# A change to a kernel

A Trainium2 kernel in raw Bass. Each change is traced through the code before it is run; then its result is given, and at the end why.

## The inputs

From the reference program:

~~~python
D_MODEL = 1024
BATCH = 1
SEQ = 1024
DEPTH = 2
DEC_BATCH = 8
DEC_SEQ = 1
PAST_LEN = 2048
PAGE_SIZE = 128
HEAD_DIM = 64
CONV_WIDTH = 256
CONV_K = 3
MLA_HEADS = 8
Q_RANK = 256
KV_RANK = 128
QK_NOPE = 64
QK_ROPE = 32
V_DIM = 64
ROPE_THETA = 10000.0
Q_BLOCK = 128
MLSTM_HEADS = 4
MLSTM_DH = 64
MLSTM_WIDTH = MLSTM_HEADS * MLSTM_DH
MLSTM_CHUNK = 64
MIX_WIDTH = CONV_WIDTH + MLA_HEADS * V_DIM + MLSTM_WIDTH
N_MIX_HEADS = MIX_WIDTH // HEAD_DIM
N_IN = 3 * CONV_WIDTH + Q_RANK + KV_RANK + QK_ROPE + 4 * MLSTM_WIDTH + 2 * MLSTM_HEADS
N_GROUPS = 4
EXPERTS_PER_GROUP = 8
N_EXPERTS = N_GROUPS * EXPERTS_PER_GROUP
TOP_K = 2
D_EXPERT = 256
MOE_BLOCK = 128
D_PLE = 256
DN_ALPHA = (2 * DEPTH) ** 0.25
DN_BETA = (8 * DEPTH) ** -0.25
LN_EPS = 1e-5
RMS_EPS = 1e-6
kernel_name = "hymba_conv_mla_mlstm_hmoe_step"
~~~

The reference program's inputs, by name, type and shape:

~~~text
x_prompt: float32 [1, 1024, 1024]
x_sample: float32 [8, 1, 1024]
cache_ckv: float32 [2, 160, 128, 128]
cache_krope: float32 [2, 160, 128, 32]
state_conv: float32 [2, 8, 2, 256]
state_mlstm_C: float32 [2, 8, 4, 64, 64]
state_mlstm_n: float32 [2, 8, 4, 64]
state_mlstm_m: float32 [2, 8, 4]
page_table: int32 [8, 16]
p_prompt: float32 [2, 1, 1024, 256]
p_sample: float32 [2, 8, 1, 256]
ln0_g: float32 [1024]
ln0_b: float32 [1024]
w_in: float32 [2, 1024, 2216]
conv_w: float32 [2, 3, 256]
q_norm_g: float32 [2, 256]
w_uq: float32 [2, 256, 768]
kv_norm_g: float32 [2, 128]
w_ukv: float32 [2, 128, 1024]
mlstm_gate_b: float32 [2, 8]
mix_norm_g: float32 [2, 1024]
w_out: float32 [2, 1024, 1024]
ln1_g: float32 [2, 1024]
ln1_b: float32 [2, 1024]
w_group: float32 [2, 1024, 4]
b_group: float32 [2, 4]
w_expert: float32 [2, 1024, 32]
b_expert: float32 [2, 32]
e_gate: float32 [2, 32, 1024, 256]
e_up: float32 [2, 32, 1024, 256]
e_down: float32 [2, 32, 256, 1024]
w_pe: float32 [2, 256, 1024]
w_pg: float32 [2, 1024, 1024]
ln2_g: float32 [2, 1024]
ln2_b: float32 [2, 1024]
~~~

## The kernel

This version passes the check below. Parts that the changes do not touch are left out, as marked.

~~~python
from contextlib import ExitStack, nullcontext
import concourse.bass as bass
from concourse import mybir
F32 = mybir.dt.float32
I32 = mybir.dt.int32
ALU = mybir.AluOpType
ACT = mybir.ActivationFunctionType
AX = mybir.AxisListType
ds = bass.ds
P = 128
D = 1024
KC = D // P
SEQ, DECB, PAST = 1024, 8, 2048
DEPTH = 2
TP = SEQ // P
NT = TP + 1
# ... lines 17 to 19 left out
CONVW, QR, KVR, ROPE, NOPE, VD = 256, 256, 128, 32, 64, 64
H, QK = 8, 96
HALF = ROPE // 2
# ... lines 23 to 31 left out
LN_EPS, RMS_EPS = 1e-5, 1e-6
SCALE = float(QK) ** -0.5
# ... lines 34 to 36 left out
XROWS = 2 * (SEQ + DECB) + P
def tile_turns(eng, tiles=NT):
    with eng.Fori(0, tiles // 2) as r:
# ... lines 40 to 43 left out
class Steps:
    def __init__(self, eng, sem, turn, steps):
        self.eng, self.sem, self.base, self.steps, self.n = eng, sem, turn * steps, steps, 0
    def did(self, ins):
        self.n += 1
        ins.then_inc(self.sem, 1)
    def wait(self):
        self.eng.wait_ge(self.sem, self.base + self.n)
# ... lines 52 to 69 stand in the diff
        return [self.sem(f"{name}{i}") for i in range(2)]
    def __exit__(self, *exc):
        if exc[0] is None and self.sems:
            nums = sorted(self.sems)
            firsts = [n for n in nums if n - 1 not in nums]
            for lo in firsts:
                hi = lo
                while hi + 1 in nums:
                    hi += 1
                self.nc.all_engine_barrier(sems_to_clear=range(lo, hi + 1))
        return self.ctx.__exit__(*exc)
def rows(t, n=P):
    return ds(t * P, n)
def of_layer(ap, layer):
    inner = "abcd"[:len(ap.shape) - 1]
    return ap[ds(layer, 1)].rearrange(f"l {' '.join(inner)} -> (l {inner[0]}) {' '.join(inner[1:])}")
def row_of_layer(ap, layer):
    return ap[ds(layer, 1), :].broadcast_to([P, ap.shape[1]])
def layer_norm_steps(dve, st, x, stats, mv, rstd_in, hold):
    st.did(dve.bn_stats(stats[:, 0, :], x[:, 0:512]))
    st.did(dve.bn_stats(stats[:, 1, :], x[:, 512:1024]))
    st.wait()
    dve.memset(hold, 0.0)
    st.did(dve.bn_aggr(mv, stats[:, :, :]))
    st.wait()
    st.did(dve.tensor_scalar(rstd_in, mv[:, 1:2], LN_EPS, None, ALU.add))
LX = KVR
class PagedCache:
# ... lines 98 to 105 left out
    def load(self, eng, d, layer, first, count, phase):
        n_phys = d["cache_ckv"].shape[1]
        with eng.Fori(0, count) as p:
# ... lines 109 to 115 left out
R_SLOTS = 3
# ... lines 117 to 121 left out
def stream_and_project(nc, d, layer, ident):
    w_tok, row = d["sb_weight"], d["sb_row"]
    entry = layer is None
    following = 0 if entry else (layer + 1) % DEPTH
    assert NT % R_SLOTS == 0
    with Phase(nc) as ph:
        name = "en" if entry else "co"
# ... lines 129 to 131 left out
        g = ph.sb(f"{name}_g", [P, D])
        b = ph.sb(f"{name}_b", [P, D])
        base = ph.sb(f"{name}_base", [P, R_SLOTS, D])
        o = ph.sb(f"{name}_o", [P, R_SLOTS, D])
        stats = ph.sb(f"{name}_stats", [P, 2, 6])
        mv = ph.sb(f"{name}_mv", [P, 2, 2])
        ve = ph.sb(f"{name}_ve", [P, 2])
        sd = ph.sb(f"{name}_sd", [P, 2])
        rs = ph.sb(f"{name}_rs", [P, 2])
        shift = ph.sb(f"{name}_shift", [P, 2])
        hold = ph.sb(f"{name}_hold", [1, 1])
        if entry:
            zero = ph.sb("en_zero", [P, N_IN])
            zero_stored = d["sw"]["zero_stored"]
        else:
            r1 = ph.sb("co_r1", [P, R_SLOTS, D])
            r2 = ph.sb("co_r2", [P, R_SLOTS, D])
            gathered = [d["sw"][f"gathered{i}"] for i in range(R_SLOTS)]
        tp = [ph.ps(f"{name}_tp{i}", [P, 4, P]) for i in range(2)]
        zp = [ph.ps(f"{name}_zp{i}", [P, 512]) for i in range(NZ)]
        gains, z_stored = ph.sem("gains"), ph.sem2("z_stored")
        loaded, stored = ([ph.sem(f"{n}{i}") for i in range(R_SLOTS)] for n in ("loaded", "stored"))
        w_loaded = [ph.sem(f"w_loaded{n}") for n in range(NZ)]
        free, var_ready, sqrt_done, a_steps, b_steps, o_ready, zeroed, scale_ready, gained = (
# ... lines 156 to 162 stand in the diff
                def load(t):
                    if t >= R_SLOTS:
                        sp.wait_ge(free, t - R_SLOTS + 1)
                    sp.dma_start(base[:, t % R_SLOTS, :], d["x_all" if entry else "BASE"][rows(t)]).then_inc(loaded[t % R_SLOTS], 16)
                def load_w(n):
# ... lines 168 to 170 left out
                for buf, which in ((g, "g"), (b, "b")):
                    src = d[f"ln0_{which}"].partition_broadcast(P) if entry else row_of_layer(d[f"ln2_{which}"], layer)
                    sp.dma_start(buf[:, :], src).then_inc(gains, 16)
# ... lines 174 to 199 left out
            @block.gpsimd
            def _(pool):
                if entry:
                    pool.memset(zero[:, :], 0.0).then_inc(zeroed, 1)
                    pool.wait_ge(zeroed, 1)
                    pool.dma_start(d["Z"][0:PAD], zero[0:PAD, :]).then_inc(zero_stored, 16)
                    pool.dma_start(d["XR"][XROWS - P:XROWS], zero[:, 0:D]).then_inc(zero_stored, 16)
                    pool.dma_start(d["YR"][XROWS - P:XROWS], zero[:, 0:D]).then_inc(zero_stored, 16)
                    pool.dma_start(d["Y"][SEQ:ROWS], zero[:, 0:D]).then_inc(zero_stored, 16)
# ... lines 209 to 211 left out
                def gather(t):
# ... lines 213 to 215 left out
                    if t == TP:
                        pool.memset(r1[:, s, :], 0.0).then_inc(zeroed, 1)
                        pool.memset(r2[:, s, :], 0.0).then_inc(zeroed, 1)
                        pool.wait_ge(zeroed, 2)
                    for k, r in ((0, r1), (1, r2)):
                        pool.indirect_dma_start(r[0:m, s, :], None, d["YR"], bass.IndirectOffsetOnAxis(ap=row[0:m, k, t:t + 1], axis=0),
                                                bounds_check=XROWS - P - 1, oob_is_err=True).then_inc(gathered[s], 16)
# ... lines 223 to 225 left out
            def _(pe):
                def transposes(t):
                    pe.wait_ge(o_ready, t + 1)
                    if t >= 1:
                        pe.wait_ge(xT_ready, 2 * t)
                    for c in range(KC):
                        last = pe.transpose(tp[c // 4][:, c % 4, :], o[:, t % R_SLOTS, c::KC], ident[:, :])
                        if c % 4 == 3:
                            last.then_inc(tp_done, 1)
# ... lines 235 to 261 left out
            def _(act):
                def root(t):
                    if t < NT:
                        act.wait_ge(var_ready, t + 1)
                        act.activation(sd[:, t % 2:t % 2 + 1], ve[:, t % 2:t % 2 + 1], ACT.Sqrt).then_inc(sqrt_done, 1)
                def normalise(t):
                    if t < NT:
                        s, k = t % R_SLOTS, t % 2
                        act.wait_ge(scale_ready, t + 1)
                        if t >= R_SLOTS:
                            act.wait_ge(stored[s], 16 * (t // R_SLOTS))
                        act.activation(o[:, s, :], base[:, s, :], ACT.Identity, bias=shift[:, k:k + 1], scale=rs[:, k:k + 1]).then_inc(free, 1)
                def store(t):
                    if t < NT:
                        act.wait_ge(o_ready, t + 1)
                        act.dma_start(d["y_all"][rows(t)], o[:, t % R_SLOTS, :]).then_inc(stored[t % R_SLOTS], 16)
                def copy_transposes(t):
                    for n in range(2):
                        act.wait_ge(tp_done, 2 * t + n + 1)
                        act.activation(xT[:, t % 2, 4 * n:4 * n + 4, :], tp[n][:, :, :], ACT.Copy).then_inc(xT_ready, 1)
# ... lines 282 to 308 left out
            def _(dve):
                def sum_and_variance(t):
                    s, r = t % R_SLOTS, t // R_SLOTS
                    st = Steps(dve, a_steps, t, 4 if entry else 6)
                    dve.wait_ge(loaded[s], 16 * (r + 1))
                    acc = base[:, s, :]
                    if not entry:
                        dve.wait_ge(gathered[s], 32 * (NT // R_SLOTS) * layer + 32 * (r + 1))
                        for k, rk in ((0, r1), (1, r2)):
                            st.did(dve.scalar_tensor_tensor(acc, rk[:, s, :], w_tok[:, k, t:t + 1], acc, ALU.mult, ALU.add))
                            st.wait()
                    layer_norm_steps(dve, st, acc, stats, mv[:, t % 2, :], ve[:, t % 2:t % 2 + 1], hold[:, :])
                    st.wait()
                    dve.sem_inc(var_ready, 1)
                    st.end()
                def scale(t):
                    k = t % 2
                    st = Steps(dve, b_steps, t, 1)
                    dve.wait_ge(sqrt_done, t + 1)
                    st.did(dve.reciprocal(rs[:, k:k + 1], sd[:, k:k + 1]))
                    st.wait()
                    dve.scalar_tensor_tensor(shift[:, k:k + 1], mv[:, k, 0:1], -1.0, rs[:, k:k + 1], ALU.mult, ALU.mult).then_inc(scale_ready, 1)
                    st.end()
                def gain(t):
                    s = t % R_SLOTS
                    dve.wait_ge(free, t + 1)
                    if t == 0:
                        dve.wait_ge(gains, 32)
                    dve.tensor_tensor(o[:, s, :], o[:, s, :], g[:, :], ALU.mult).then_inc(gained, 1)
                    dve.wait_ge(gained, t + 1)
                    dve.tensor_tensor(o[:, s, :], o[:, s, :], b[:, :], ALU.add).then_inc(o_ready, 1)
# ... lines 340 to 355 left out
def mla_prepare(nc, d, layer, ident, cache):
    with Phase(nc) as ph:
# ... lines 358 to 368 left out
        sd = ph.sb("mp_sd", [P, 2])
        rs = ph.sb("mp_rs", [P, 2])
# ... lines 371 to 380 left out
        tp = ph.ps("mp_tp", [P, 4, P])
# ... lines 382 to 388 left out
        w_split, lat_ready, tp_done = ph.sem("w_split"), ph.sem("lat_ready"), ph.sem("tp_done")
# ... lines 390 to 393 left out
        with nc.Block() as block:
            @block.sync
            def _(sp):
                sp.dma_start(zq[:, 0, :], d["Z"][PAD:PAD + P, C_Q:C_Q + MLA_COLS]).then_inc(z_first, 16)
                sp.dma_start(gq[:, :], row_of_layer(d["q_norm_g"], layer)).then_inc(g_loaded, 16)
                sp.dma_start(gkv[:, :], row_of_layer(d["kv_norm_g"], layer)).then_inc(g_loaded, 16)
                sp.dma_start(trig[:, :, :], d["c_trig"].rearrange("(t p) n -> p t n", p=P)).then_inc(g_loaded, 16)
                sp.dma_start(wuq[:, :, :], of_layer(d["w_uq"], layer).rearrange("(k p) n -> p k n", k=2)).then_inc(w_loaded, 16)
                sp.dma_start(wukv[:, :, :].rearrange("p h n -> p (h n)"), of_layer(d["w_ukv"], layer)).then_inc(w_loaded, 16)
                sp.dma_start(cache.table[:, :], d["page_table"]).then_inc(cache.table_loaded, 16)
                sp.dma_start(zq[:, 1:, :], d["Z"][PAD + P:PAD + ROWS, C_Q:C_Q + MLA_COLS].rearrange("(t p) n -> p t n", p=P)).then_inc(z_loaded, 16)
                sp.wait_ge(cache.table_loaded, 16)
                cache.load(sp, d, layer, 0, cache.COUNTS[0], 0)
# ... lines 407 to 409 left out
            def _(act):
# ... lines 411 to 417 left out
                def queries_out(t, s, r):
# ... lines 419 to 423 left out
                    act.dma_start(d["QT"][:, :, rows(t)].rearrange("h p n -> p h n"), qT[:, s]).then_inc(q_stored[s], 16)
                def turn(t, s, r, first, last_tile):
# ... lines 426 to 429 left out
                    for n in range(2):
                        act.wait_ge(q_done, 2 * t + n + 1)
                        act.activation(q[:, 4 * n:4 * n + 4, :], qp[n][:, :, :], ACT.Copy).then_inc(q_copied, 1)
                    act.wait_ge(kv_done, 2 * t + 2)
                    act.wait_ge(kv_stored[s], 16 * (3 * r + 1))
                    act.activation(v[:, s, :], vp[:, :], ACT.Copy).then_inc(v_ready, 1)
                    act.wait_ge(kT_ready, 3 * t + 4)
                    act.dma_start(d["KT"][:, :, rows(t)].rearrange("h p n -> p h n"), kT[:, s]).then_inc(kv_stored[s], 16)
                    act.wait_ge(v_ready, t + 2)
                    act.dma_start(d["V"][rows(t)], v[:, s, :]).then_inc(kv_stored[s], 16)
                    act.dma_start(of_layer(d["ckv_all"], layer)[rows(t)], ckvn[:, s, :]).then_inc(kv_stored[s], 16)
                    act.dma_start(of_layer(d["krope_all"], layer)[rows(t)], kpad[:, s, NOPE:]).then_inc(c_stored[s], 16)
# ... lines 442 to 448 left out
                act.activation(wuk[:, :, :], wukv[:, :, 0:NOPE], ACT.Copy).then_inc(w_split, 1)
                act.activation(wuv[:, :, :], wukv[:, :, NOPE:], ACT.Copy).then_inc(w_split, 1)
# ... lines 451 to 458 left out
            def _(dve):
# ... lines 460 to 484 left out
                def turn(t, s, r, first, last_tile):
                    st = Steps(dve, r_steps, t, ROTATE_STEPS)
                    dve.wait_ge(tp_done, t + 1)
                    dve.tensor_copy(cT[:, s, :, :], tp[:, 0:3, :]).then_inc(cT_ready, 1)
# ... lines 489 to 518 left out
            @block.tensor
            def _(pe):
# ... lines 521 to 526 left out
                def turn(t, s, r, first, last_tile):
                    pe.wait_ge(lat_ready, t + 1)
                    for c in range(2):
                        pe.transpose(tp[:, c, :], cqn[:, c * P:(c + 1) * P], ident[:, :])
                    pe.transpose(tp[:, 2, :], ckvn[:, s, :], ident[:, :])
                    pe.transpose(tp[0:QK, 3, :], kpad[:, s, :], ident[:, :]).then_inc(tp_done, 1)
# ... lines 533 to 548 left out
                skewed_turns(pe, turn)
                queries(NT - 1)
PAIRS = H // 2
AT_ORDER = [(7, 0), (6, 1), (5, 2), (4, 3)]
AT_AHEAD = 3
# ... lines 554 to 571 stand in the diff
    order = {n: i for i, n in enumerate(n for n in range(len(units)) if finished(n))}
    with Phase(nc) as ph:
        qT = ph.sb("at_qT", [QK, 2, 2, SEQ])
        kT = ph.sb("at_kT", [QK, 2, 2, SEQ])
        v = ph.sb("at_v", [P, 2, TP, 2 * VD])
        mask = ph.sb("at_mask", [P, P])
        wide = [[ph.sb(f"at_{name}{s}{size}", [P, 4 * (2 - size), P]) for s in range(2)] for name in ("p", "pT") for size in range(2)]
        probs, pT = wide[0:2], wide[2:4]
        mx = ph.sb("at_mx", [P, 4])
        nmx = ph.sb("at_nmx", [P, 4])
        total = ph.sb("at_total", [P, 4])
        inv = ph.sb("at_inv", [P, 2, 2, 2])
        oT = ph.sb("at_oT", [P, 2, P])
# ... lines 585 to 595 stand in the diff
        cwr = ph.sb("cv_wr", [P, 3, CONVW])
        cch = ph.sb("cv_cch", [P, 3, 2 * CONVW])
        cb = ph.sb("cv_b", [P, CONVW])
        u = ph.sb("cv_u", [P, 3, CONVW])
        yc = ph.sb("cv_y", [P, CONVW])
# ... lines 601 to 603 left out
        with nc.Block() as block:
            @block.sync
            def _(sp):
                sp.dma_start(mask[:, :], d["c_causal"]).then_inc(mask_loaded, 16)
                for j in range(PAIRS):
                    if j >= 2:
                        sp.wait_ge(o_done, 8 * (j - 1))
                    sp.dma_start(qT[:, j % 2], d["QT"][2 * j:2 * j + 2, :, 0:SEQ].rearrange("h p n -> p h n")).then_inc(loaded[j % 2], 16)
                    sp.dma_start(kT[:, j % 2], d["KT"][2 * j:2 * j + 2, :, 0:SEQ].rearrange("h p n -> p h n")).then_inc(loaded[j % 2], 16)
                    sp.dma_start(v[:, j % 2], d["V"][0:SEQ, 2 * j * VD:(2 * j + 2) * VD].rearrange("(b p) n -> p b n", p=P)).then_inc(loaded[j % 2], 16)
                    if j:
                        cache.load(sp, d, layer, cache.COUNTS[0] + 14 * (j - 1), 14 if j < PAIRS - 1 else 28, 1)
            @block.tensor
            def _(pe):
                def scores(n):
                    j, s, qb = units[n]
                    pe.wait_ge(loaded[j % 2], 48 * (j // 2 + 1))
                    before = n - (2 if small(n) else 4)
                    if before >= 0:
                        pe.wait_ge(p_ready, before + 1)
                    keys = (qb + 1) * P
                    for c in range(0, keys, 512):
                        last = pe.matmul(scores_of(n)[:, c:min(c + 512, keys)], qT[:, j % 2, s, qb * P:(qb + 1) * P],
                                         kT[:, j % 2, s, c:min(c + 512, keys)], start=True, stop=True)
                    last.then_inc(s_done, 1)
                def transposes(n):
                    pe.wait_ge(p_ready, n + 1)
                    for e, k, blocks in turned.of_unit[n]:
                        if k:
                            pe.wait_ge(copied[e], k)
                        for kb in blocks:
                            last = pe.transpose(tp[e][:, kb % 4, :], probs[small(n)][units[n][1]][:, kb, :], ident[:, :])
                        last.then_inc(tp_done[e], 1)
                def weighted(n):
                    j, _, qb = units[n]
                    for m in (n - 2, n):
                        for e, k, _ in turned.of_unit[m]:
# ... lines 641 to 668 stand in the diff
                dve.wait_ge(mask_loaded, 16)
                def maximum(n):
                    qb, k = units[n][2], n % 4
                    out = scores_of(n)
                    dve.wait_ge(s_done, n + 1)
                    diag = out[:, qb * P:(qb + 1) * P]
                    st.did(dve.tensor_tensor(diag, diag, mask[:, :], ALU.add))
                    st.wait()
                    st.did(dve.tensor_reduce(mx[:, k:k + 1], out[:, 0:(qb + 1) * P], AX.X, ALU.max))
                    st.wait()
                    dve.tensor_scalar(nmx[:, k:k + 1], mx[:, k:k + 1], -SCALE, None, ALU.mult).then_inc(mx_ready, 1)
                def copies(n):
                    for e, k, blocks in turned.of_unit[n]:
                        if e == 0:
                            dve.wait_ge(tp_done[0], k + 1)
                            dve.tensor_copy(pT[small(n)][units[n][1]][:, blocks[0]:blocks[-1] + 1, :],
                                            tp[0][:, blocks[0] % 4:blocks[-1] % 4 + 1, :]).then_inc(copied[0], 1)
                def normalised(n):
# ... lines 687 to 695 stand in the diff
                    if n < len(units):
                        copies(n)
# ... lines 698 to 707 stand in the diff
                    _, s, qb = units[n]
                    k = n % 4
                    act.wait_ge(mx_ready, n + 1)
                    act.activation(probs[small(n)][s][:, 0:qb + 1, :].rearrange("p b n -> p (b n)"), scores_of(n)[:, 0:(qb + 1) * P], ACT.Exp,
                                   bias=nmx[:, k:k + 1], scale=SCALE, accum_out=total[:, k:k + 1]).then_inc(p_ready, 1)
                def copies(n):
                    for e, k, blocks in turned.of_unit[n]:
                        if e == 1:
                            act.wait_ge(tp_done[1], k + 1)
                            act.activation(pT[small(n)][units[n][1]][:, blocks[0]:blocks[-1] + 1, :],
# ... lines 718 to 726 stand in the diff
                    exponentials(n)
# ... lines 728 to 737 stand in the diff
                for s in range(2):
                    act.wait_ge(y_stored[s], 16 * PAIRS // 2)
            @block.gpsimd
            def _(pool):
                IN_ALL = 64 * TP + 48
                pool.dma_start(cwr[:, :, :].rearrange("p k n -> p (k n)"),
                               d["conv_w"].rearrange("l k n -> l (k n)")[ds(layer, 1), :].broadcast_to([P, 3 * CONVW])).then_inc(cv_w, 16)
# ... lines 745 to 755 left out
                with pool.Fori(0, TP) as t:
# ... lines 757 to 766 left out
                    pool.dma_start(d["Y"][rows(t), 0:CONVW], yc[:, :]).then_inc(cv_out, 16)
# ... lines 768 to 778 left out
                st.base = 9 * TP
# ... lines 780 to 789 left out
def mlstm_prompt(nc, d, layer, ident, cache, sample):
    with Phase(nc) as ph:
# ... lines 792 to 836 left out
        v_steps, x_free, scaled, tp_done = ph.sem("v_steps"), ph.sem("x_free"), ph.sem("scaled"), ph.sem("tp_done")
        qT_ready, kT_ready, a_done, e_ready = ph.sem("qT_ready"), ph.sem("kT_ready"), ph.sem("a_done"), ph.sem("e_ready")
        d_ready, s_ready, n_done, u_done = ph.sem("d_ready"), ph.sem("s_ready"), ph.sem("n_done"), ph.sem("u_done")
        st_ready, den_ready, y_ready, so_ready = ph.sem("st_ready"), ph.sem("den_ready"), ph.sem("y_ready"), ph.sem("so_ready")
# ... lines 841 to 848 left out
        with nc.Block() as block:
            @block.sync
            def _(sp):
                sp.dma_start(gz[:, :, :], d["Z"][PAD:PAD + SEQ, C_MI:C_MI + 2 * NH].rearrange("(c p) n -> p c n", p=P)).then_inc(loaded0, 16)
                sp.dma_start(gbias[:, :], row_of_layer(d["mlstm_gate_b"], layer)).then_inc(loaded0, 16)
# ... lines 854 to 870 left out
            def _(pool):
                sample.clear(pool)
            @block.tensor
            def _(pe):
# ... lines 875 to 927 left out
            def _(dve):
# ... lines 929 to 982 left out
                def scale(v, t, s, r):
                    wi, ws = (cols[:, k, ds(t, 1), :].rearrange("p c h -> p (c h)") for k in (1, 2))
                    xq, xk, xv = (x[:, s, i * MW:(i + 1) * MW].rearrange("p (h n) -> p h n", h=NH) for i in range(3))
                    dve.wait_ge(x_loaded[s], 16 * (r + 1))
                    dve.wait_ge(n_done, t + 1)
                    v.did(dve.tensor_scalar(ks[:, s], xk, DH ** -0.5, None, ALU.mult))
                    v.did(dve.tensor_tensor(qs[:, s], xq, wi.unsqueeze(2).broadcast_to([P, NH, DH]), ALU.mult))
                    v.did(dve.tensor_copy(vx[:, s, :, 0:DH], xv))
                    v.wait()
                    v.did(dve.tensor_tensor(vw[:, s], vx[:, s], ws.unsqueeze(2).broadcast_to([P, NH, VX]), ALU.mult))
                    v.wait()
                    dve.sem_inc(scaled, 1)
# ... lines 995 to 1043 left out
            def _(act):
# ... lines 1045 to 1090 left out
        self.loaded = ph.sem("step_loaded")
# ... lines 1092 to 1114 left out
R_PT = R_WPE + 2 * ROW_B
# ... lines 1116 to 1151 left out
class SampleInputs:
# ... lines 1153 to 1161 left out
        self.loaded = ph.sem("sa_loaded")
        self.cleared = ph.sem("sa_cleared")
    def clear(self, pool):
        pool.memset(self.cn[:, :], 0.0).then_inc(self.cleared, 1)
        pool.memset(self.own[:, :, :], 0.0).then_inc(self.cleared, 1)
        pool.memset(self.qlat[:, :, :], 0.0).then_inc(self.cleared, 1)
        pool.memset(self.qrd[:, :, :, :], 0.0).then_inc(self.cleared, 1)
        pool.memset(self.krnT[:, :], 0.0).then_inc(self.cleared, 1)
# ... lines 1170 to 1182 left out
def sample_attention(nc, d, layer, ident, cache, step, sample, out):
# ... lines 1184 to 1187 left out
    NCH = PAGES + 1
    place = {r: n for n, r in enumerate(SA_ROUNDS)}
    with Phase(nc) as ph:
        S = ph.sb("sa_S", [P, 2, SK])
# ... lines 1192 to 1196 left out
        pT = ph.sb("sa_pT", [P, NCH, P])
# ... lines 1198 to 1201 left out
        inv = ph.sb("sa_inv", [P, 2])
# ... lines 1203 to 1209 left out
        prep, q_ready, tp_done, out_dve, out_act = (ph.sem(n) for n in ("prep", "q_ready", "tp_done", "out_dve", "out_act"))
        sc_done, S_ready, steps, mx_ready, p_ready = (ph.sem(n) for n in ("sc_done", "S_ready", "steps", "mx_ready", "p_ready"))
        o_done, on_ready, oT_done, ol_ready = (ph.sem(n) for n in ("o_done", "on_ready", "oT_done", "ol_ready"))
# ... lines 1213 to 1215 left out
        with nc.Block() as block:
            @block.sync
            def _(sp):
                step.load(sp, d, layer)
                out.load_first(sp, d, layer)
                sp.wait_ge(att_ready, 1)
                sp.dma_start(d["Y"][SEQ:SEQ + DECB, CONVW:CONVW + H * VD], att[:, :]).then_inc(out_done, 16)
                sp.wait_ge(out_done, 16)
            @block.gpsimd
            def _(pool):
                pool.memset(S[:, :, PAST + DECB:], 0.0).then_inc(S_padded, 1)
            @block.tensor
            def _(pe):
                def turned(r):
# ... lines 1230 to 1251 left out
                def scores(i):
                    g, n = divmod(i, 4)
                    r = place["T", i]
                    pe.wait_ge(out_dve, 3 * r + 3)
                    pe.wait_ge(out_act, 2 * r + 2)
                    if i >= 2:
                        pe.wait_ge(S_ready, i - 1)
                    out = scp[i % 2]
                    for j in range(4):
                        pe.matmul(out[32 * j:32 * j + 32, :], qlat[:, 4 * g + j, :], cT[:, i % 2, j].rearrange("p c n -> p (c n)"),
                                  start=True, stop=False, skip_group_check=True)
                    for c in range(4):
                        for j in range(4):
                            last = pe.matmul(out[32 * j:32 * j + 32, c * P:(c + 1) * P], qrd[:, 4 * g + j, c, :], krT[:, i % 2, j, :],
                                             start=False, stop=True, skip_group_check=True)
                    last.then_inc(sc_done, 1)
# ... lines 1268 to 1321 left out
            def _(dve):
                st = Steps(dve, steps, 0, 0)
                def copied(r):
# ... lines 1325 to 1340 left out
                def maximum(i):
                    g, n = divmod(i, 4)
                    dve.wait_ge(S_ready, i + 1)
                    st.did(dve.tensor_reduce(mxp[:, g, n:n + 1], S[:, g, n * 512:(n + 1) * 512], AX.X, ALU.max))
                    if n == 3:
                        st.wait()
                        st.did(dve.tensor_reduce(mx[:, g:g + 1], mxp[:, g, :], AX.X, ALU.max))
                        st.wait()
                        dve.tensor_scalar(nmx[:, g:g + 1], mx[:, g:g + 1], -SCALE, None, ALU.mult).then_inc(mx_ready, 1)
                def normalised(g):
                    dve.wait_ge(p_ready, g + 1)
                    st.did(dve.reciprocal(inv[:, g:g + 1], total[:, g:g + 1]))
                    st.wait()
                    dve.wait_ge(o_done, g + 1)
                    dve.tensor_scalar(on[:, g, :], misc[:, 0:KVR], inv[:, g:g + 1], None, ALU.mult).then_inc(on_ready, 1)
# ... lines 1356 to 1411 left out
                def exponentials(g):
                    act.wait_ge(mx_ready, g + 1)
                    act.activation(S[:, g, 0:PAST + DECB], S[:, g, 0:PAST + DECB], ACT.Exp, bias=nmx[:, g:g + 1], scale=SCALE,
                                   accum_out=total[:, g:g + 1]).then_inc(p_ready, 1)
# ... lines 1416 to 1432 left out
        self.nc, self.base = nc, base
    def at(self, name, offset, shape, dt=F32):
        return self.nc.alloc_sbuf_tensor_at(name, shape, dt, offset=self.base + offset)
SLOTS = 4
# ... lines 1437 to 1454 left out
def mix_route_experts(nc, d, layer, ident, step, out):
    w_tok, dx = d["sb_weight"], d["sb_row"]
    wout, mixg, y, g1, y_loaded = out.wout, out.mixg, out.y, out.g1, out.y_loaded
    place = out.place
    with Phase(nc) as ph:
# ... lines 1460 to 1462 left out
        sd = ph.sb("op_sd", [P, 16])
# ... lines 1464 to 1466 left out
        stats = ph.sb("op_stats", [P, 2, 6])
        mv = ph.sb("op_mv", [P, 2])
# ... lines 1469 to 1473 left out
        before = ph.sb("ro_before", [P, P])
        ones = ph.sb("ro_ones", [P, P])
        part = ph.sb("ro_part", [P, 1])
# ... lines 1477 to 1514 left out
        pT = place.at("op_pT", R_PT, [P, 2, 2, P])
# ... lines 1516 to 1534 left out
        bank = [ph.ps(f"op_bank{i}", [P, 512]) for i in range(8)]
# ... lines 1536 to 1547 left out
        y_ready, ty_done, ty_dve, ty_act, o_done = (ph.sem(n) for n in ("y_ready", "ty_done", "ty_dve", "ty_act", "o_done"))
        x_ready, var_ready, xd_done, h1_ready = (ph.sem(n) for n in ("x_ready", "var_ready", "xd_done", "h1_ready"))
# ... lines 1550 to 1555 left out
        loaded = [ph.sem(f"loaded{i}") for i in range(SLOTS)]
        stored = ph.sem2("stored")
        slot_free, tp_done, xT_dve, gu_done = (ph.sem(n) for n in ("slot_free", "tp_done", "xT_dve", "gu_done"))
# ... lines 1559 to 1565 left out
        with nc.Block() as block:
            @block.sync
            def _(sp):
# ... lines 1569 to 1618 left out
                for b in range(1, SLOTS):
                    row = row_of(b)
# ... lines 1621 to 1626 left out
                with sp.Fori(1, -(-BLOCKS // SLOTS)) as r:
                    for s in range(SLOTS):
                        b = SLOTS * r + s
                        with sp.If(b < used):
                            e, row = expert_of(b), row_of(b)
# ... lines 1632 to 1635 left out
            def _(pool):
                pool.wait_ge(dx_ready, 1)
                for t in range(NT):
                    m = P if t < TP else DECB
                    for k in range(2):
                        pool.indirect_dma_start(d["XR"], bass.IndirectOffsetOnAxis(ap=dx[0:m, k, t:t + 1], axis=0),
                                                h1[0:m, t, :], None, bounds_check=XROWS - P - 1, oob_is_err=True).then_inc(scattered, 16)
            @block.tensor
            def _(pe):
                def y_turned(t):
# ... lines 1646 to 1792 left out
            def _(act):
# ... lines 1794 to 1875 left out
                def turn(now, before, after):
# ... lines 1877 to 1880 left out
                    if before:
                        b0, s0, r0 = before
                        k = SLOTS // 2 * r0 + s0 // 2
                        row = act.value_load(tab[0:1, ds(4 * b0 + 1, 1)], min_val=0, max_val=XROWS - P)
# ... lines 1885 to 1894 left out
            def _(dve):
# ... lines 1896 to 2104 left out
                do(TT(rank[:, :, :], rank[:, :, :], start[:, :].unsqueeze(1).broadcast_to([P, NT, NE]), ALU.add))
# ... lines 2106 to 2110 left out
                do(TS(tx[:, :], bincl[:, :], part[:, 0:1], None, ALU.is_le))
# ... lines 2112 to 2116 left out
                do(dve.scalar_tensor_tensor(tabf[:, 1:2], part[:, :], float(P), tabf[:, 1:2], ALU.mult, ALU.add))
# ... lines 2118 to 2127 left out
                def rows_turned(b, s, r):
                    for n in range(2):
                        dve.wait_ge(tp_done, 2 * b + n + 1)
                        dve.tensor_copy(xT[:, s % 2, 4 * n:4 * n + 4, :], tpe[n]).then_inc(xT_dve, 1)
                def turn(now, before, after):
# ... lines 2133 to 2138 left out
                    if before:
                        b0, s0, r0 = before
                        dve.wait_ge(stored[s0 % 2], 16 * (SLOTS // 2 * r0 + s0 // 2 + 1))
                        dve.wait_ge(y_done, b0 + 1)
                        dve.tensor_copy(ye[:, s0 % 2, 0:512], yp[0][:, :]).then_inc(y_dve, 1)
                        dve.wait_ge(slot_free, b0 + SLOTS + 1)
                        dve.tensor_copy(ye[:, s0 % 2, 512:], yp[1][:, :]).then_inc(y_dve, 1)
                    if now:
                        dve.wait_ge(ht_done, b + 1)
# ... lines 2148 to 2154 stand in the diff
        d[name] = nc.dram_tensor(f"scratch_{name}", shape, F32, kind="Internal").ap()
    with ExitStack() as ctx:
        ident = ctx.enter_context(nc.sbuf_tensor("ident", [P, P], F32))
        d["sb_weight"] = ctx.enter_context(nc.sbuf_tensor("route_weight", [P, 2, NT], F32))
        d["sb_row"] = ctx.enter_context(nc.sbuf_tensor("route_row", [P, 2, NT], mybir.dt.uint32))
        d["sw"] = {n: ctx.enter_context(nc.semaphore(f"sw_{n}")) for n in
                   ("zero_stored", "cv_w", "cv_in", "cv_out", "cv_state", "scattered", "gathered0", "gathered1", "gathered2")}
        with Phase(nc) as ph:
            got = ph.sem("ident_loaded")
            with nc.Block() as block:
                @block.sync
                def _(sp):
# ... lines 2167 to 2173 stand in the diff
                with Phase(nc) as prompt:
                    cache = PagedCache(prompt)
                    sample = SampleInputs(prompt)
                    mla_prepare(nc, d, layer, ident, cache)
                    attention(nc, d, layer, ident, cache)
# ... lines 2179 to 2185 stand in the diff
    inv = (np.float32(10000.0) ** (-np.arange(HALF, dtype=np.float32) / np.float32(HALF))).astype(np.float32)
    pos = np.concatenate([np.arange(SEQ), np.full(P, PAST)]).astype(np.float32)
    ang = (pos[:, None] * inv).astype(np.float32)
    q, k = np.arange(P)[:, None], np.arange(P)[None, :]
# ... lines 2190 to 2202 left out
OUTS = [("y_all", (ROWS, D)), ("ckv_all", (DEPTH, ROWS, KVR)), ("krope_all", (DEPTH, ROWS, ROPE)),
# ... lines 2204 to 2206 left out
PLAIN = ["cache_ckv", "cache_krope", "state_conv", "state_mlstm_C", "state_mlstm_n", "state_mlstm_m", "page_table",
         "ln0_g", "ln0_b", "w_in", "conv_w", "q_norm_g", "w_uq", "kv_norm_g", "w_ukv", "mlstm_gate_b", "mix_norm_g",
         "w_out", "ln1_g", "ln1_b", "e_gate", "e_up", "e_down", "w_pe", "w_pg", "ln2_g", "ln2_b"]
def laid_out(inputs):
# ... lines 2211 to 2214 left out
    a["x_all"] = np.concatenate([xp, xs, np.zeros((rest, D), np.float32)], 0)
    pp, ps = np.asarray(inputs["p_prompt"])[:, 0], np.asarray(inputs["p_sample"])[:, :, 0]
    a["p_all"] = np.concatenate([pp, ps, np.zeros((DEPTH, rest, DPLE), np.float32)], 1)
# ... lines 2218 to 2229 left out
    for n, shape in OUTS:
# ... lines 2231 to 2240 left out
~~~

## The check

Each version is built for the chip and then run in the instruction-level simulator with its race detector on. The run must end, and the outputs must be finite and agree with the reference within bounds. A version can fail by a data race, a semaphore race, a deadlock, NaN or inf, wrong values, a read of memory that it has not written, or a refusal by the build. The simulator fills memory that was never written with NaN and refuses most reads of bytes that still belong to an earlier tile. The race detector takes semaphore waits and drains, with what follows from them, as order. Queue order serves between TensorE's matmuls and transposes, except in the row-tile case below; on another engine it does not order a compute instruction's write after an earlier compute instruction's read, whatever the distance. It also counts as data races, when nothing orders them, two engines on one PSUM bank and 32-partition quadrant, reads included; two matmuls from different row tiles of one tiling mode into one bank and quadrant; and two Pool instructions in which different Q7 cores both read or both write the same 16 partitions, the cores being counted from each operand's start partition. A wait on an engine's compute instruction covers its earlier compute instructions. Most reads of SBUF or PSUM bytes last written under another tensor's name are refused, padding included.

## Change 1, to the kernel above

~~~diff
--- before.py
+++ after.py
@@ -52,18 +52,22 @@
     def end(self):
         assert self.n == self.steps, (self.n, self.steps)
 class Phase:
+    made = {}
     def __init__(self, nc):
         self.nc, self.sems = nc, []
     def __enter__(self):
         self.ctx = ExitStack()
         self.ctx.__enter__()
         return self
+    def fresh(self, name):
+        self.made[name] = self.made.get(name, 0) + 1
+        return name if self.made[name] == 1 else f"{name}_{self.made[name]}"
     def sb(self, name, shape, dt=F32):
-        return self.ctx.enter_context(self.nc.sbuf_tensor(name, shape, dt))
+        return self.ctx.enter_context(self.nc.sbuf_tensor(self.fresh(name), shape, dt))
     def ps(self, name, shape, dt=F32):
-        return self.ctx.enter_context(self.nc.psum_tensor(name, shape, dt))
+        return self.ctx.enter_context(self.nc.psum_tensor(self.fresh(name), shape, dt))
     def sem(self, name):
-        s = self.ctx.enter_context(self.nc.semaphore(name))
+        s = self.ctx.enter_context(self.nc.semaphore(self.fresh(name)))
         self.sems.append(s.num)
         return s
     def sem2(self, name):
@@ -156,7 +160,7 @@
             ph.sem(n) for n in ("free", "var_ready", "sqrt_done", "a_steps", "b_steps", "o_ready", "zeroed", "scale_ready", "gained"))
         tp_done, xT_ready, z_done, z_ready, z_ended = (ph.sem(n) for n in ("tp_done", "xT_ready", "z_done", "z_ready", "z_ended"))
         def projecting(eng):
-            return nullcontext() if entry else eng.If(layer + 1 < LAYERS)
+            return nullcontext()
         with nc.Block() as block:
             @block.sync
             def _(sp):
@@ -554,18 +558,13 @@
 AT_UNITS = [(j, s, qb) for j in range(PAIRS) for turn in AT_ORDER for s in range(2) for qb in turn]
 class TurnedGroups:
     def __init__(self):
-        self.of_unit, self.of_output = {}, {}
+        self.of_unit = {}
         count = [0, 0]
-        for n in range(len(AT_UNITS) + 2):
-            if n < len(AT_UNITS):
-                _, s, qb = AT_UNITS[n]
-                parts = [(1, range(0, 4)), (0, range(4, qb + 1))] if qb >= 4 else [(1 - s, range(0, qb + 1))]
-                self.of_unit[n] = [(e, count[e] + (0 if k == 0 or parts[0][0] != e else 1), blocks) for k, (e, blocks) in enumerate(parts)]
-                for e, _ in parts:
-                    count[e] += 1
-            if n >= 2 and AT_UNITS[n - 2][1] == 1:
-                self.of_output[n - 2] = count[0]
-                count[0] += 1
+        for n, (_, s, qb) in enumerate(AT_UNITS):
+            parts = [(1, range(0, 4)), (0, range(4, qb + 1))] if qb >= 4 else [(1 - s, range(0, qb + 1))]
+            self.of_unit[n] = [(e, count[e], blocks) for e, blocks in parts]
+            for e, _ in parts:
+                count[e] += 1
 def attention(nc, d, layer, ident, cache):
     units, turned = AT_UNITS, TurnedGroups()
     finished = lambda n: 0 <= n < len(units) and units[n][1] == 1
@@ -585,11 +584,11 @@
         y = ph.sb("at_y", [P, 2, TP, 2 * VD])
         sc = [ph.ps(f"at_s{i}", [P, SEQ]) for i in range(2)] + [ph.ps("at_s2", [P, 512])]
         tp = [ph.ps(f"at_tp{i}", [P, 4, P]) for i in range(2)]
-        op = ph.ps("at_o", [P, P])
+        op = ph.ps("at_o", [P, 4, P])
         mask_loaded, loaded, y_stored = ph.sem("mask_loaded"), ph.sem2("loaded"), ph.sem2("y_stored")
         s_done, steps, mx_ready, p_ready = ph.sem("s_done"), ph.sem("steps"), ph.sem("mx_ready"), ph.sem("p_ready")
         tp_done, copied = ph.sem2("tp_done"), ph.sem2("copied")
-        o_done, oT_ready = ph.sem("o_done"), ph.sem("oT_ready")
+        o_done, oT_ready, y_turned, y_ready = ph.sem("o_done"), ph.sem("oT_ready"), ph.sem("y_turned"), ph.sem("y_ready")
         scores_of = lambda n: sc[2] if units[n][2] < 4 else sc[units[n][1]]
         small = lambda n: int(units[n][2] < 4)
         cw = ph.sb("cv_w", [P, CONVW, 3])
@@ -641,28 +640,29 @@
                             pe.wait_ge(copied[e], k + 1)
                     if order[n]:
                         pe.wait_ge(oT_ready, order[n])
+                    if order[n] >= 2:
+                        pe.wait_ge(y_ready, order[n] // 2 * 2)
                     for kb in range(qb + 1):
                         for g in range(4):
                             part = slice(32 * g, 32 * g + 32)
-                            last = pe.matmul(op[part, :], v[:, j % 2, kb, part], pT[small(n)][g // 2][:, kb, :],
+                            last = pe.matmul(op[part, order[n] % 2, :], v[:, j % 2, kb, part], pT[small(n)][g // 2][:, kb, :],
                                              start=(kb == 0), stop=(kb == qb), skip_group_check=True)
                     last.then_inc(o_done, 1)
                 def output_turned(n):
-                    k = turned.of_output[n]
-                    pe.wait_ge(oT_ready, order[n] + 1)
-                    pe.wait_ge(copied[0], k)
-                    pe.transpose(tp[0][:, 0, :], oT[:, order[n] % 2, :], ident[:, :]).then_inc(tp_done[0], 1)
+                    pe.wait_ge(oT_ready, order[n] // 2 * 2 + 2)
+                    pe.transpose(op[:, 2 + order[n] % 2, :], oT[:, order[n] % 2, :], ident[:, :]).then_inc(y_turned, 1)
                 for n in range(AT_AHEAD):
                     scores(n)
                 for n in range(len(units) + 2):
                     if n < len(units):
                         transposes(n)
+                    if n + AT_AHEAD < len(units):
+                        scores(n + AT_AHEAD)
                     if finished(n - 1):
                         weighted(n - 1)
-                    if finished(n - 2):
+                    if n % 4 == 1 and n > 4:
+                        output_turned(n - 3)
                         output_turned(n - 2)
-                    if n + AT_AHEAD < len(units):
-                        scores(n + AT_AHEAD)
             @block.vector
             def _(dve):
                 st = Steps(dve, steps, 0, 0)
@@ -687,9 +687,9 @@
                     j, _, qb = units[n]
                     if qb == AT_ORDER[0][0] and j >= 2:
                         dve.wait_ge(y_stored[j % 2], 16 * (j // 2))
-                    dve.wait_ge(tp_done[0], turned.of_output[n] + 1)
-                    dve.tensor_tensor(y[:, j % 2, qb, :].rearrange("p (s n) -> p s n", s=2), tp[0][:, 0, :].rearrange("p (s n) -> p s n", s=2),
-                                      inv[:, n // 4 % 2, small(n), :].unsqueeze(2).broadcast_to([P, 2, VD]), ALU.mult).then_inc(copied[0], 1)
+                    dve.wait_ge(y_turned, order[n] // 2 * 2 + 2)
+                    dve.tensor_tensor(y[:, j % 2, qb, :].rearrange("p (s n) -> p s n", s=2), op[:, 2 + order[n] % 2, :].rearrange("p (s n) -> p s n", s=2),
+                                      inv[:, n // 4 % 2, small(n), :].unsqueeze(2).broadcast_to([P, 2, VD]), ALU.mult).then_inc(y_ready, 1)
                 for n in range(AT_AHEAD):
                     maximum(n)
                 for n in range(len(units) + 2):
@@ -698,10 +698,11 @@
                         dve.wait_ge(p_ready, n + 1)
                         st.did(dve.reciprocal(inv[:, n // 4 % 2, small(n), units[n][1]:units[n][1] + 1], total[:, n % 4:n % 4 + 1]))
                         st.wait()
-                    if finished(n - 2):
-                        normalised(n - 2)
                     if n + AT_AHEAD < len(units):
                         maximum(n + AT_AHEAD)
+                    if n % 4 == 1 and n > 4:
+                        normalised(n - 3)
+                        normalised(n - 2)
             @block.scalar
             def _(act):
                 def exponentials(n):
@@ -718,9 +719,9 @@
                                            tp[1][:, blocks[0] % 4:blocks[-1] % 4 + 1, :], ACT.Copy).then_inc(copied[1], 1)
                 def output_out(n):
                     act.wait_ge(o_done, order[n] + 1)
-                    act.activation(oT[:, order[n] % 2, :], op[:, :], ACT.Copy).then_inc(oT_ready, 1)
+                    act.activation(oT[:, order[n] % 2, :], op[:, order[n] % 2, :], ACT.Copy).then_inc(oT_ready, 1)
                 def pair_stored(j):
-                    act.wait_ge(copied[0], turned.of_output[16 * j + 15] + 1)
+                    act.wait_ge(y_ready, 8 * (j + 1))
                     act.dma_start(d["Y"][0:SEQ, CONVW + 2 * j * VD:CONVW + (2 * j + 2) * VD].rearrange("(b p) n -> p b n", p=P),
                                   y[:, j % 2]).then_inc(y_stored[j % 2], 16)
                 for n in range(AT_AHEAD):
@@ -728,10 +729,10 @@
                 for n in range(len(units) + 2):
                     if n < len(units):
                         copies(n)
+                    if n + AT_AHEAD < len(units):
+                        exponentials(n + AT_AHEAD)
                     if finished(n - 1):
                         output_out(n - 1)
-                    if n + AT_AHEAD < len(units):
-                        exponentials(n + AT_AHEAD)
                     if n % 16 == 2 and n > 2:
                         pair_stored(n // 16 - 1)
                 pair_stored(PAIRS - 1)
@@ -2148,7 +2149,114 @@
                         dve.tensor_copy(heT[:, s % 2, :, :], htp[s % 2]).then_inc(hT_ready, 1)
                 rows_turned(0, 0, 0)
                 overlapped_turns(dve, used, turn)
+def combine_last(nc, d, layer, ident):
+    w_tok, row = d["sb_weight"], d["sb_row"]
+    with Phase(nc) as ph:
+        g = ph.sb("fi_g", [P, D])
+        b = ph.sb("fi_b", [P, D])
+        base = ph.sb("fi_base", [P, NT, D])
+        r1 = ph.sb("fi_r1", [P, NT, D])
+        r2 = ph.sb("fi_r2", [P, NT, D])
+        o = ph.sb("fi_o", [P, 4, D])
+        diag = ph.sb("fi_diag", [P, 2, NT, P])
+        stats = ph.sb("fi_stats", [P, 2, 2, 6])
+        mv = ph.sb("fi_mv", [P, 2, 2])
+        ve = ph.sb("fi_ve", [P, 2])
+        sd = ph.sb("fi_sd", [P, 2])
+        rs = ph.sb("fi_rs", [P, 2])
+        shift = ph.sb("fi_shift", [P, 2])
+        acc = [ph.ps(f"fi_acc{i}", [P, D]) for i in range(4)]
+        gains = ph.sem("gains")
+        loaded, gathered = ([ph.sem(f"{n}{t}") for t in range(NT)] for n in ("loaded", "rows_in"))
+        stored = [ph.sem(f"stored{i}") for i in range(4)]
+        zeroed, diag_ready, summed, stat_steps = (ph.sem(n) for n in ("zeroed", "diag_ready", "summed", "stat_steps"))
+        var_ready, sqrt_done, rs_ready, scale_ready, scaled, gained, o_ready = (
+            ph.sem(n) for n in ("var_ready", "sqrt_done", "rs_ready", "scale_ready", "scaled", "gained", "o_ready"))
+        with nc.Block() as block:
+            @block.sync
+            def _(sp):
+                for t in range(NT):
+                    sp.dma_start(base[:, t, :], d["BASE"][rows(t)]).then_inc(loaded[t], 16)
+                    if t == 0:
+                        for buf, which in ((g, "ln2_g"), (b, "ln2_b")):
+                            sp.dma_start(buf[:, :], row_of_layer(d[which], layer)).then_inc(gains, 16)
+                for t in range(NT):
+                    sp.wait_ge(o_ready, t + 1)
+                    sp.dma_start(d["y_all"][rows(t)], o[:, t % 4, :]).then_inc(stored[t % 4], 16)
+                for s in range(4):
+                    sp.wait_ge(stored[s], 16 * len(range(s, NT, 4)))
+            @block.gpsimd
+            def _(pool):
+                for t in range(NT):
+                    m = P if t < TP else DECB
+                    if t == TP:
+                        pool.wait_ge(zeroed, 2)
+                    for k, r in ((0, r1), (1, r2)):
+                        pool.indirect_dma_start(r[0:m, t, :], None, d["YR"], bass.IndirectOffsetOnAxis(ap=row[0:m, k, t:t + 1], axis=0),
+                                                bounds_check=XROWS - P - 1, oob_is_err=True).then_inc(gathered[t], 16)
+            @block.tensor
+            def _(pe):
+                pe.wait_ge(diag_ready, 2 * NT)
+                for t in range(NT):
+                    pe.wait_ge(loaded[t], 16)
+                    if t >= 4:
+                        pe.wait_ge(scaled, t - 3)
+                    for n in range(2):
+                        pe.matmul(acc[t % 4][:, n * 512:(n + 1) * 512], ident[:, :], base[:, t, n * 512:(n + 1) * 512], start=True, stop=False)
+                    pe.wait_ge(gathered[t], 32)
+                    for n in range(2):
+                        for k, r in ((0, r1), (1, r2)):
+                            last = pe.matmul(acc[t % 4][:, n * 512:(n + 1) * 512], diag[:, k, t, :], r[:, t, n * 512:(n + 1) * 512],
+                                             start=False, stop=(k == 1))
+                        last.then_inc(summed, 1)
+            @block.vector
+            def _(dve):
+                dve.memset(r1[:, TP, :], 0.0).then_inc(zeroed, 1)
+                dve.memset(r2[:, TP, :], 0.0).then_inc(zeroed, 1)
+                def sum_and_variance(t):
+                    k = t % 2
+                    for n in range(2):
+                        dve.wait_ge(summed, 2 * t + n + 1)
+                        dve.bn_stats(stats[:, k, n, :], acc[t % 4][:, n * 512:(n + 1) * 512]).then_inc(stat_steps, 1)
+                    dve.wait_ge(stat_steps, 3 * t + 2)
+                    dve.bn_aggr(mv[:, k, :], stats[:, k, :, :]).then_inc(stat_steps, 1)
+                    dve.wait_ge(stat_steps, 3 * t + 3)
+                    dve.tensor_scalar(ve[:, k:k + 1], mv[:, k, 1:2], LN_EPS, None, ALU.add).then_inc(var_ready, 1)
+                def scale(t):
+                    k = t % 2
+                    dve.wait_ge(sqrt_done, t + 1)
+                    dve.reciprocal(rs[:, k:k + 1], sd[:, k:k + 1]).then_inc(rs_ready, 1)
+                    dve.wait_ge(rs_ready, t + 1)
+                    dve.scalar_tensor_tensor(shift[:, k:k + 1], mv[:, k, 0:1], -1.0, rs[:, k:k + 1], ALU.mult, ALU.mult).then_inc(scale_ready, 1)
+                def gain(t):
+                    s = t % 4
+                    dve.wait_ge(scaled, t + 1)
+                    if t == 0:
+                        dve.wait_ge(gains, 32)
+                    dve.tensor_tensor(o[:, s, :], o[:, s, :], g[:, :], ALU.mult).then_inc(gained, 1)
+                    dve.wait_ge(gained, t + 1)
+                    dve.tensor_tensor(o[:, s, :], o[:, s, :], b[:, :], ALU.add).then_inc(o_ready, 1)
+                for t in range(NT):
+                    sum_and_variance(t)
+                    if t:
+                        gain(t - 1)
+                    scale(t)
+                gain(NT - 1)
+            @block.scalar
+            def _(act):
+                for t in range(NT):
+                    for k in range(2):
+                        act.activation(diag[:, k, t, :], ident[:, :], ACT.Copy, scale=w_tok[:, k, t:t + 1]).then_inc(diag_ready, 1)
+                for t in range(NT):
+                    k = t % 2
+                    act.wait_ge(var_ready, t + 1)
+                    act.activation(sd[:, k:k + 1], ve[:, k:k + 1], ACT.Sqrt).then_inc(sqrt_done, 1)
+                    act.wait_ge(scale_ready, t + 1)
+                    if t >= 4:
+                        act.wait_ge(stored[t % 4], 16 * (t // 4))
+                    act.activation(o[:, t % 4, :], acc[t % 4][:, :], ACT.Identity, bias=shift[:, k:k + 1], scale=rs[:, k:k + 1]).then_inc(scaled, 1)
 def decoder_trunk(nc, d):
+    Phase.made.clear()
     for name, shape in (("Z", (PAD + ROWS, N_IN)), ("XR", (XROWS, D)), ("YR", (XROWS, D)),
                         ("Y", (ROWS, D)), ("QT", (H, QK, ROWS)), ("KT", (H, QK, ROWS)), ("V", (ROWS, H * VD)),
                         ("BASE", (ROWS, D))):
@@ -2167,7 +2275,7 @@
                     sp.dma_start(ident[:, :], d["c_ident"]).then_inc(got, 16)
                     sp.wait_ge(got, 16)
         stream_and_project(nc, d, None, ident)
-        with nc.Fori(0, LAYERS) as layer:
+        for layer in range(LAYERS):
             with Phase(nc) as samples:
                 step = StepInputs(samples)
                 out = OutputInputs(nc, samples)
@@ -2179,7 +2287,9 @@
                     mlstm_prompt(nc, d, layer, ident, cache, sample)
                     sample_attention(nc, d, layer, ident, cache, step, sample, out)
                 mix_route_experts(nc, d, layer, ident, step, out)
-            stream_and_project(nc, d, layer, ident)
+            if layer + 1 < LAYERS:
+                stream_and_project(nc, d, layer, ident)
+        combine_last(nc, d, LAYERS - 1, ident)
 LAYERS = DEPTH
 def constants():
     import numpy as np
~~~

### Trace

1. Hunks, in order.
- `Phase`: adds `made` and `fresh`; SBUF, PSUM and semaphore names get a suffix on repeat.
- `projecting`: always `nullcontext()`.
- `TurnedGroups`: `of_output` removed; group counts of `tp[0]`, `copied[0]` cover only unit groups.
- Attention memory: `op` grows from [P,P] to [P,4,P]; new `y_turned`, `y_ready`.
- PE: `weighted` writes slot `order % 2` and waits `y_ready`; output transposes go to `op` slots 2 and 3, in pairs at n%4==1; `scores` moves before `weighted`.
- DVE: `normalised` reads `op`, in pairs, after `maximum`.
- ACT: `output_out` follows `exponentials`; `pair_stored` waits `y_ready`.
- New `combine_last`: SBUF `fi_*`, eight PSUM banks, about 34 semaphores.
- Trunk: Python loop over layers, no stream after the last layer, then `combine_last`.

2. PSUM in attention. `sc` takes 2+2+1 banks, `tp` 2, and `op` is 4*128*4 = 2048 bytes, one bank. That is 8 of 8, as before, since the smaller `op` also needed a bank.

3. Turned groups. Unit 0 (s 0, qb 7): (1, 0, 0..3), (0, 0, 4..7). Unit 1 (s 0, qb 0): e=1, k=1. Unit 2: (1, 2), (0, 1). Unit 3 (s 1): e=0, k=2. Each e occurs once per unit, so reading `count[e]` before the increment gives consecutive indices. `transposes` waits `copied[e]` >= k and the copy waits `tp_done` >= k+1. The removed output groups leave both counters together: `then_inc(y_turned, 1)` and `then_inc(y_ready, 1)` replaced them.

4. All four `op` slots share a bank. Can PE meet a reader there? Orders: unit 2→0, 3→1, 6→2, 7→3. PE runs weighted(2) at n=3, weighted(3) at n=4 after `oT_ready` >= 1, then at n=5 both transposes after `oT_ready` >= 2. DVE waits `y_turned` >= 2, so neither transpose is in flight. weighted(6), at n=7, waits `oT_ready` >= 2 and `y_ready` >= 2. ACT's read of order 2 waits `o_done` >= 3, which follows DVE's reads. Every pairing is closed. Middle: order 8 (unit 18) waits `y_ready` >= 8. Last: weighted(63) at n=64, transposes of 62 and 63 at n=65, inside `range(66)`.

5. Does `start` on one slot harm another? The Trainium skill's PSUM page says first_mm clears bits over the bank and written quadrants, not data. Each g owns its quadrant; its accumulation runs without another group open there, and finished slots are only read. No matmul here uses a partial row tile, since the contraction is 128 keys.

6. Do the moves make a cycle? At turn n, PE does transposes(n), scores(n+3), weighted(n-1). A small score waits `p_ready` >= n+2, supplied by ACT at turn n-2. A large one needs `p_ready` >= n. DVE maximum(n+3) waits scores(n+3), which now wait for less. ACT exponentials(n+3) wait that maximum, then output_out(n-1) waits weighted(n-1). DVE's paired `normalised` waits transposes of the same turn, which need ACT output from the previous turn. weighted(6) at turn 7 needs `y_ready` 2 from DVE turn 5. No edge points forward.

7. Buffer reuse after the moves. exp(n+3) overwrites the `probs` of unit n-1: its `mx_ready` chains to scores(n+3), after transposes(n-1) on PE. `pT` of unit n+4 is written after `tp_done` of transposes(n+4), which follow weighted(n+2). `oT` slot 0 is rewritten at order 2 after `o_done` 3, and that matmul waited `y_ready` 2, hence `y_turned` 2. `inv[:,0]` is read by normalised(2) at turn 5 and rewritten at turn 8; `st.wait()` at turns 6 and 7 waits on later DVE instructions and covers the read. `nmx` slot reuse is behind DVE's `p_ready` >= n+1. All close.

8. `y`. `pair_stored(0)` at ACT n=18 waits `y_ready` 8; normalised(14), (15) run at DVE n=17. Final `y_ready` 32 arrives at n=65. The j=2 write waits `y_stored[0]` >= 16, issued at ACT turn 18, well before DVE turn 37. Closed.

9. `combine_last` space: 8 KiB for g and b, 108 KiB for base, r1 and r2, 16 KiB for o, 9 KiB for diag, about 141 KiB, under about 208. PSUM: four [P,1024] fp32 tensors take exactly 8 banks; the attention banks have been released.

10. PE and readers of `acc`. The base matmuls use start=True in each half, then two diag matmuls accumulate and the second increments `summed`. DVE waits 2t+n+1, so while it reads half 0, PE may write only half 1 of that tile's `acc`, a different bank. ACT reads both after `scale_ready`, which follows both bn_stats. PE at t=4 waits `scaled` >= 1, at t=8 >= 5, releasing acc[0]. Engines and dtypes are legal: fp32 PSUM, SBUF matmul operands, no Pool access to PSUM.

11. Counters. `stat_steps` has 3t before tile t, +2 for statistics, +1 for bn_aggr: waits 3t+2 and 3t+3 match. `ve` read ends at `sqrt_done`; `sd` read is covered by `scale_ready`; `mv`, `rs`, `shift` of t are released by gain(t)'s `scaled` >= t+1 before sum(t+2). `o` slot 0 at t=4 waits `stored[0]` 16, at t=8 32; the final waits are 48, 32, 32, 32. DVE's multiply and add have `gained` between them. gain(0) comes after sum(1), which needs only PE, so there is no cycle.

12. Uninitialised rows? The last tile gathers 8 rows; rows 8..127 of r1 and r2 are zeroed by DVE and Pool waits `zeroed` 2 before overwriting 0..7. PE waits `gathered` 32. A contraction mixes partitions, so a NaN in padded `w_tok` or BASE would spread into live rows, where the old elementwise sum kept it in its row. Writers of `w_tok` and BASE are left out; the old path read all 128 rows of both, and a NaN-rejecting check applied to those same values. `x_all` padding is zeros and `Y`'s padding rows are zeroed at entry. Nothing printed makes them non-finite.

13. Python loop. `ds(layer, 1)`, `(layer+1) % DEPTH` and the `gathered` base 96*layer accept an int; the only streaming layer is 0, base 0. `combine_last` uses its own `rows_in` semaphores, all awaited by PE before the phase's clearing barrier. `projecting` is always true where reached, since the call is under `if layer + 1 < LAYERS`. y_all written early by layer 0 is overwritten after phase barriers.

14. Names. `fresh` covers `sb`, `ps` and `sem`, but `at` still calls `alloc_sbuf_tensor_at(name, ...)`, now traced twice for `op_pT` and its kin. Is a repeated name refused? Semaphore names such as `tp_done` were already repeated in the old code, yet tensors had the `en`/`co` prefixes. The printed lines show no refusal for `at`, and the Trainium skill does not say. It stays a real risk of H.

15. Forecast. The riskiest new access is weighted(6) writing the `op` bank that DVE reads; `pe.wait_ge(y_ready, order[n] // 2 * 2)` closes it. All traced orders, counts and spaces hold. The repeated `at` names are the main open risk, then padded rows in the diagonal contraction. A pass is more likely than a refusal.

Verdict before the run: it passes the check (chance of passing: 66 in 100).

### Result

The version passed the check.

## Why change 1 passed

A near version failed with a data race:

~~~text
PsumBankConflict: PSUM bank conflict (core 0): Activation READ(at_o) and the earlier PE WRITE(at_o) both use PSUM bank 7, partitions 0-31, and nothing orders them: the earlier instruction is PE instruction #751 and engine Activation is only synchronized with PE instructions through #742.
Prior Instruction I-2193 :  PE Matmult wait:S[copied0]>=3 out=[dt.float32@at_o_set+128:[[512, 32], [1, 128]]] in=[dt.float32@at_pT01_set:[[512, 128], [1, 128]], dt.float32@at_v_set:[[2048, 128], [1, 32]]] start_tensor_calc=True stop_tensor_calc=True tile_size=(128, 32) tile_position=(0, 0) 
[cut]
~~~

From that version to this one (the hunks that bear on the fault; 5 others are left out):

~~~diff
--- before.py
+++ after.py
@@ -639,6 +639,8 @@
                         for e, k, _ in turned.of_unit[m]:
                             pe.wait_ge(copied[e], k + 1)
+                    if order[n]:
+                        pe.wait_ge(oT_ready, order[n])
                     if order[n] >= 2:
-                        pe.wait_ge(oT_ready, order[n] - 1)
+                        pe.wait_ge(y_ready, order[n] // 2 * 2)
                     for kb in range(qb + 1):
                         for g in range(4):
~~~

The version holds because `weighted` takes the whole bank of `at_o` from its readers, not just one slot. `op = ph.ps("at_o", [P, 4, P])` is 2048 bytes, so all four slots are one PSUM bank. Two waits guard a write. `if order[n]: pe.wait_ge(oT_ready, order[n])` puts it after ACT's copy of the previous output, and `pe.wait_ge(y_ready, order[n] // 2 * 2)` puts it after DVE's reads of the earlier pairs.

The near version waited on `oT_ready` only for `order[n] >= 2`, and then only for `order[n] - 1`. Its message names PE #751, a write at `at_o_set+128` (slot 1) with `S[copied0]>=3`. Unit 3 has order 1, and its e=0 group has k=2, which gives exactly that wait. For order 1 no wait covered ACT's copy of the previous output, so the write could meet an ACT read, likely order 0's copy from slot 0. The message has ACT synchronized only through #742.

The deciding rule comes from the stated check and the Trainium skill's PSUM page: two engines on one bank and quadrant collide even at different columns. The `if order[n]` wait also stood in the kernel before the change, and this version keeps it.

The trace in hindsight. The forecast was right. Step 4 decided it: it listed orders 0 to 3, walked 0 to 2 by hand and named `oT_ready` >= 1 ahead of weighted(3), the wait missing from the near version. Step 15 ranked the `y_ready` wait as the riskiest line; the near run shows the `oT_ready` wait beside it, which step 4 also tested. Step 12 rested on the left-out writers of `w_tok` and BASE, and step 14 on unseen builder behaviour for names in `at`; step 13 leaned on left-out stream lines for the ordering of `y_all`. The result settles the first two for this check: the build accepted the repeated names and nothing non-finite appeared. What a chip does was not run.

To carry over. When a PSUM tile gains slots inside one bank, check each engine's access against every other engine's access to any slot of that bank and quadrant, starting with the first reuse (order 1 here), since a wait sized for slot reuse leaves it open.
